# Sliding-window pooling moved from Vector to GpSimd with its own scratch, an earlier release of the norm PSUM bank, and new slot offsets for the rotary stages

A Trainium2 kernel in raw Bass, reviewed for correctness before it was run.

## The reference

~~~python
import math
import jax, jax.numpy as jnp
from jax import lax
import numpy as np
D_MODEL = 2048
BATCH = 1
SEQ = 256
DEPTH = 2
N_META = 16
GRID_W = 64
Q_BLOCK = 128
MIX_WIDTH = D_MODEL
BRANCH_W = MIX_WIDTH // 4
EPS = 1e-6
ROPE_THETA = 500000.0
AXIAL_THETA = 10000.0
A_V_DIM = 128
A_HEADS = BRANCH_W // A_V_DIM
A_QK_DIM = A_V_DIM // 2
A_ROT = A_QK_DIM // 4
B_HEAD_DIM = 128
B_HEADS = BRANCH_W // B_HEAD_DIM
B_KV_HEADS = B_HEADS // 2
C_V_DIM = 128
C_HEADS = BRANCH_W // C_V_DIM
C_NOPE = 128
C_ROPE = 64
C_Q_LORA = 3 * D_MODEL // 16
C_KV_LORA = D_MODEL // 8
POOL_WINDOWS = (2, 4, 8, 16)
D_GROUPS = len(POOL_WINDOWS)
D_GROUP_DIM = BRANCH_W // D_GROUPS
IN_SIZES = (
    A_HEADS * 2 * A_QK_DIM,
    A_HEADS * 2 * A_QK_DIM,
    A_HEADS * A_V_DIM,
    BRANCH_W,
    B_HEADS * B_HEAD_DIM,
    B_KV_HEADS * B_HEAD_DIM,
    B_KV_HEADS * B_HEAD_DIM,
    BRANCH_W,
    C_Q_LORA,
    C_KV_LORA,
    C_ROPE,
    BRANCH_W,
    BRANCH_W,
    BRANCH_W,
)
IN_COLS = sum(IN_SIZES)
kernel_name = 'hybrid_parallel_heads_encoder'
def rms_norm(x, w):
    x32 = x.astype(jnp.float32)
    y = x32 * lax.rsqrt(jnp.mean(x32 * x32, axis=-1, keepdims=True) + EPS)
    return (y * w.astype(jnp.float32)).astype(x.dtype)
def rope_table(pos, dim, theta):
    inv = theta ** (-jnp.arange(0, dim, 2, dtype=jnp.float32) / dim)
    ang = pos.astype(jnp.float32)[:, None] * inv[None, :]
    return jnp.cos(ang), jnp.sin(ang)
def apply_rope(x, cos, sin):
    half = x.shape[-1] // 2
    x1, x2 = x[..., :half], x[..., half:]
    c = cos.astype(x.dtype)
    s = sin.astype(x.dtype)
    return jnp.concatenate([x1 * c - x2 * s, x1 * s + x2 * c], axis=-1)
def softmax32(s, scale):
    return jax.nn.softmax(s.astype(jnp.float32) * scale, axis=-1)
def over_query_blocks(attend, qs):
    meta = tuple(q[:, :N_META] for q in qs)
    def to_blocks(q):
        b, l = q.shape[:2]
        n = (l - N_META) // Q_BLOCK
        return jnp.moveaxis(q[:, N_META:].reshape(b, n, Q_BLOCK, *q.shape[2:]), 1, 0)
    blocks = tuple(to_blocks(q) for q in qs)
    out = lax.map(lambda qb: attend(*qb), blocks)
    out = jnp.moveaxis(out, 0, 1)
    out = out.reshape(out.shape[0], -1, *out.shape[3:])
    return jnp.concatenate([attend(*meta), out], axis=1)
def diff_attention(q_raw, k_raw, v_raw, q_norm_w, k_norm_w, lam_params, subln_w, lambda_init, cos, sin):
    b, l = q_raw.shape[:2]
    q = rms_norm(q_raw.reshape(b, l, A_HEADS, 2, A_QK_DIM), q_norm_w)
    k = rms_norm(k_raw.reshape(b, l, A_HEADS, 2, A_QK_DIM), k_norm_w)
    c, s = cos[:, None, None, :], sin[:, None, None, :]
    q = jnp.concatenate([apply_rope(q[..., :A_ROT], c, s), q[..., A_ROT:]], axis=-1)
    k = jnp.concatenate([apply_rope(k[..., :A_ROT], c, s), k[..., A_ROT:]], axis=-1)
    v = v_raw.reshape(b, l, A_HEADS, A_V_DIM)
    lp = lam_params.astype(jnp.float32)
    lam = jnp.exp(jnp.sum(lp[0] * lp[1])) - jnp.exp(jnp.sum(lp[2] * lp[3])) + lambda_init
    scale = A_QK_DIM ** -0.5
    def attend(qb):
        p = softmax32(jnp.einsum('bqhmd,bkhmd->bhmqk', qb, k), scale)
        w = (p[:, :, 0] - lam * p[:, :, 1]).astype(v.dtype)
        return jnp.einsum('bhqk,bkhd->bqhd', w, v)
    o = over_query_blocks(attend, (q,))
    o = rms_norm(o, subln_w) * (1.0 - lambda_init)
    return o.reshape(b, l, BRANCH_W)
def axial_gqa(q_raw, k_raw, v_raw, q_norm_w, k_norm_w, cos_r, sin_r, cos_c, sin_c):
    b, l = q_raw.shape[:2]
    q = rms_norm(q_raw.reshape(b, l, B_HEADS, B_HEAD_DIM), q_norm_w)
    k = rms_norm(k_raw.reshape(b, l, B_KV_HEADS, B_HEAD_DIM), k_norm_w)
    v = v_raw.reshape(b, l, B_KV_HEADS, B_HEAD_DIM)
    half = B_HEAD_DIM // 2
    def axial(t):
        return jnp.concatenate([
            apply_rope(t[..., :half], cos_r[:, None, :], sin_r[:, None, :]),
            apply_rope(t[..., half:], cos_c[:, None, :], sin_c[:, None, :])], axis=-1)
    q, k = axial(q), axial(k)
    rep = B_HEADS // B_KV_HEADS
    scale = B_HEAD_DIM ** -0.5
    def attend(qb):
        bq, nq = qb.shape[:2]
        qg = qb.reshape(bq, nq, B_KV_HEADS, rep, B_HEAD_DIM)
        p = softmax32(jnp.einsum('bqgrd,bkgd->bgrqk', qg, k), scale).astype(v.dtype)
        return jnp.einsum('bgrqk,bkgd->bqgrd', p, v).reshape(bq, nq, BRANCH_W)
    return over_query_blocks(attend, (q,))
def latent_attention(cq_raw, ckv_raw, kr_raw, q_lat_w, kv_lat_w, w_uq, w_ukv, q_norm_w, k_norm_w, cos, sin):
    b, l = cq_raw.shape[:2]
    c_q = rms_norm(cq_raw, q_lat_w)
    c_kv = rms_norm(ckv_raw, kv_lat_w)
    q = jnp.einsum('blr,rn->bln', c_q, w_uq).reshape(b, l, C_HEADS, C_NOPE + C_ROPE)
    kv = jnp.einsum('blr,rn->bln', c_kv, w_ukv).reshape(b, l, C_HEADS, C_NOPE + C_V_DIM)
    q_nope = rms_norm(q[..., :C_NOPE], q_norm_w[:C_NOPE])
    q_rope = apply_rope(rms_norm(q[..., C_NOPE:], q_norm_w[C_NOPE:]), cos[:, None, :], sin[:, None, :])
    k_nope = rms_norm(kv[..., :C_NOPE], k_norm_w[:C_NOPE])
    v = kv[..., C_NOPE:]
    k_rope = apply_rope(rms_norm(kr_raw, k_norm_w[C_NOPE:]), cos, sin)
    scale = (C_NOPE + C_ROPE) ** -0.5
    def attend(qn, qr):
        s = (jnp.einsum('bqhd,bkhd->bhqk', qn, k_nope).astype(jnp.float32)
             + jnp.einsum('bqhd,bkd->bhqk', qr, k_rope).astype(jnp.float32))
        p = softmax32(s, scale).astype(v.dtype)
        return jnp.einsum('bhqk,bkhd->bqhd', p, v).reshape(qn.shape[0], qn.shape[1], BRANCH_W)
    return over_query_blocks(attend, (q_nope, q_rope))
def multiscale_pool(u, w_group, scale):
    b, l, _ = u.shape
    u32 = u.astype(jnp.float32)
    cs = jnp.concatenate([jnp.zeros((b, 1, BRANCH_W), jnp.float32), lax.cumsum(u32, axis=1)], axis=1)
    t = jnp.arange(l)
    outs = []
    for g, w in enumerate(POOL_WINDOWS):
        lo = jnp.clip(t - w // 2, 0, l)
        hi = jnp.clip(t + w - w // 2, 0, l)
        sl = slice(g * D_GROUP_DIM, (g + 1) * D_GROUP_DIM)
        csg = cs[..., sl]
        cnt = (hi - lo).astype(jnp.float32)[None, :, None]
        mean = (jnp.take(csg, hi, axis=1) - jnp.take(csg, lo, axis=1)) / cnt
        outs.append(mean - u32[..., sl])
    pooled = jnp.stack(outs, axis=2).astype(u.dtype)
    mixed = jnp.einsum('blgc,gcd->blgd', pooled, w_group).reshape(b, l, BRANCH_W)
    return mixed * scale
def hybrid_layer(x, norm_w, w_in, w_out, a_q_norm, a_k_norm, a_lambda, a_subln, b_q_norm, b_k_norm,
                 c_q_lat_norm, c_kv_lat_norm, c_w_uq, c_w_ukv, c_q_norm, c_k_norm, d_w_group, d_scale,
                 lambda_init, tabs):
    cos_a, sin_a, cos_r, sin_r, cos_c, sin_c, cos_m, sin_m = tabs
    h = rms_norm(x, norm_w)
    proj = jnp.einsum('bld,dn->bln', h, w_in)
    split_points = [int(v) for v in np.cumsum(IN_SIZES)[:-1]]
    (aq, ak, av, ag, bq, bk, bv, bg, cq, ckv, ckr, cg, du, dg) = jnp.split(proj, split_points, axis=-1)
    ya = diff_attention(aq, ak, av, a_q_norm, a_k_norm, a_lambda, a_subln, lambda_init, cos_a, sin_a)
    yb = axial_gqa(bq, bk, bv, b_q_norm, b_k_norm, cos_r, sin_r, cos_c, sin_c)
    yc = latent_attention(cq, ckv, ckr, c_q_lat_norm, c_kv_lat_norm, c_w_uq, c_w_ukv, c_q_norm, c_k_norm, cos_m, sin_m)
    yd = multiscale_pool(du, d_w_group, d_scale)
    y = jnp.concatenate([ya * jax.nn.silu(ag), yb * jax.nn.silu(bg),
                         yc * jax.nn.silu(cg), yd * jax.nn.silu(dg)], axis=-1)
    return x + jnp.einsum('bln,nd->bld', y, w_out)
def setup_inputs(seed: int = 0) -> dict:
    key = jax.random.key(seed)
    ks = jax.random.split(key, 24)
    f32 = jnp.float32
    def nrm(k, shape, scale):
        return jax.random.normal(k, shape, f32) * scale
    def gain(k, shape):
        return 1.0 + 0.02 * jax.random.normal(k, shape, f32)
    return {
        'x': nrm(ks[0], (BATCH, SEQ, D_MODEL), 1.0),
        'meta_tokens': nrm(ks[1], (N_META, D_MODEL), 1.0),
        'norm_w': gain(ks[2], (DEPTH, D_MODEL)),
        'w_in': nrm(ks[3], (DEPTH, D_MODEL, IN_COLS), D_MODEL ** -0.5),
        'w_out': nrm(ks[4], (DEPTH, MIX_WIDTH, D_MODEL), MIX_WIDTH ** -0.5),
        'a_q_norm': gain(ks[5], (DEPTH, A_QK_DIM)),
        'a_k_norm': gain(ks[6], (DEPTH, A_QK_DIM)),
        'a_lambda': nrm(ks[7], (DEPTH, 4, A_QK_DIM), 0.1),
        'a_subln': gain(ks[8], (DEPTH, A_V_DIM)),
        'b_q_norm': gain(ks[9], (DEPTH, B_HEAD_DIM)),
        'b_k_norm': gain(ks[10], (DEPTH, B_HEAD_DIM)),
        'c_q_lat_norm': gain(ks[11], (DEPTH, C_Q_LORA)),
        'c_kv_lat_norm': gain(ks[12], (DEPTH, C_KV_LORA)),
        'c_w_uq': nrm(ks[13], (DEPTH, C_Q_LORA, C_HEADS * (C_NOPE + C_ROPE)), C_Q_LORA ** -0.5),
        'c_w_ukv': nrm(ks[14], (DEPTH, C_KV_LORA, C_HEADS * (C_NOPE + C_V_DIM)), C_KV_LORA ** -0.5),
        'c_q_norm': gain(ks[15], (DEPTH, C_NOPE + C_ROPE)),
        'c_k_norm': gain(ks[16], (DEPTH, C_NOPE + C_ROPE)),
        'd_w_group': nrm(ks[17], (DEPTH, D_GROUPS, D_GROUP_DIM, D_GROUP_DIM), D_GROUP_DIM ** -0.5),
        'd_scale': gain(ks[18], (DEPTH, BRANCH_W)),
    }
def reference(x, meta_tokens, norm_w, w_in, w_out, a_q_norm, a_k_norm, a_lambda, a_subln, b_q_norm, b_k_norm,
              c_q_lat_norm, c_kv_lat_norm, c_w_uq, c_w_ukv, c_q_norm, c_k_norm, d_w_group, d_scale):
    b, n_tok, d = x.shape
    rows = n_tok // GRID_W
    l = N_META + n_tok
    h = jnp.concatenate([jnp.broadcast_to(meta_tokens[None].astype(x.dtype), (b, N_META, d)), x], axis=1)
    pos = jnp.arange(l, dtype=jnp.int32)
    cos_a, sin_a = rope_table(pos, A_ROT, ROPE_THETA)
    cos_m, sin_m = rope_table(pos, C_ROPE, ROPE_THETA)
    row_pos = jnp.concatenate([jnp.full((N_META,), -1, jnp.int32),
                               jnp.repeat(jnp.arange(rows, dtype=jnp.int32), GRID_W)])
    col_pos = jnp.concatenate([jnp.arange(N_META, dtype=jnp.int32),
                               jnp.tile(jnp.arange(GRID_W, dtype=jnp.int32), rows)])
    cos_r, sin_r = rope_table(row_pos, B_HEAD_DIM // 2, AXIAL_THETA)
    cos_c, sin_c = rope_table(col_pos, B_HEAD_DIM // 2, AXIAL_THETA)
    tabs = (cos_a, sin_a, cos_r, sin_r, cos_c, sin_c, cos_m, sin_m)
    for i in range(DEPTH):
        lambda_init = 0.8 - 0.6 * math.exp(-0.3 * i)
        h = hybrid_layer(h, norm_w[i], w_in[i], w_out[i], a_q_norm[i], a_k_norm[i], a_lambda[i], a_subln[i],
                         b_q_norm[i], b_k_norm[i], c_q_lat_norm[i], c_kv_lat_norm[i], c_w_uq[i], c_w_ukv[i],
                         c_q_norm[i], c_k_norm[i], d_w_group[i], d_scale[i], lambda_init, tabs)
    return h[:, N_META:]
_drawn_inputs = setup_inputs
def setup_inputs(seed=0):
    import zlib
    import numpy as np
    out = dict(_drawn_inputs(seed))
    spreads = {}
    factors = {'norm_w': 3.504,
     'a_q_norm': 8.0,
     'a_k_norm': 8.0,
     'a_subln': 30.103,
     'b_q_norm': 8.0,
     'b_k_norm': 8.0,
     'c_q_lat_norm': 8.0,
     'c_kv_lat_norm': 8.0,
     'c_q_norm': 8.0,
     'c_k_norm': 8.0,
     'd_scale': 8.0}
    for name, (base, spread) in spreads.items():
        noise = np.random.default_rng([zlib.crc32(name.encode()), seed]).standard_normal(out[name].shape)
        drawn = base * np.exp(spread * noise) if base else spread * noise
        out[name] = __import__('jax').numpy.asarray(drawn.astype(out[name].dtype))
    for name, factor in factors.items():
        out[name] = (out[name] * factor).astype(out[name].dtype)
    return out
~~~

## The kernel before

This version passed the check below.

Parts that the change does not touch are left out, as marked.

~~~python
import math
from contextlib import ExitStack
import numpy as np
from concourse import mybir
D_MODEL, SEQ, DEPTH, N_META, GRID_W = 2048, 256, 2, 16, 64
L = N_META + SEQ
EPS = 1e-6
KT = D_MODEL // 128
CK = 4
CHUNK = CK * 256
N_PAIRS = 23
O_PAIRS = D_MODEL // 256
U_CHUNKS = 5
LEAD_PAIRS = 4
SLOTS = 4 * N_PAIRS + U_CHUNKS + 4 * O_PAIRS
ENTRIES = (SLOTS + 1) // 2
RAW, RING, AHEAD = 3, 4, 3
WARM = 5
K_BLOCKS = [(0, 128), (128, 128), (256, L - 256)]
OFF = dict(aq=0, ak=512, av=1024, ag=1536, bq=2048, bk=2560, bv=2816, bg=3072, cq=3584, ckv=3968,
           ckr=4224, cg=4288, du=4800, dg=5312)
PAIRS = [("cq", 0), ("ckv", 0), ("cqr", 2), ("cg", 0), ("cg", 2), ("du", 0), ("du", 2),
         ("aq", 0), ("ak", 0), ("av", 0), ("ag", 0), ("aq", 2), ("ak", 2), ("av", 2), ("ag", 2),
         ("bk", 0), ("bv", 0), ("bq", 0), ("bg", 0), ("bq", 2), ("bg", 2), ("dg", 0), ("dg", 2)]
PC = dict(norm=0, aq=16, ak=17, sub=18, bq=19, bk=21, cq=23, ckv=26, qn=28, qr=30, kn=31, kr=33, dsc=34)
N_PAR = 38
B_HEAD_AT = (0, 2, 1, 3)
PAIRED = ("bq", "bk", "qn", "kn")
N_MATS = 3 * 128
CC = dict(ident=0, ones=128, halves=256, edge=N_MATS,
          **{name: N_MATS + 64 + L * i
             for i, name in enumerate(("cos_a", "sin_a", "neg_b", "cos_b", "sin_b", "cos_c", "sin_c"))})
N_CONST = N_MATS + 64 + 7 * L
def lambda_init(layer):
    return 0.8 - 0.6 * math.exp(-0.3 * layer)
UP_TILES = (2, 2, 2, 4, 3)
# ... lines 37 to 46 left out
    return [(q, min(128, L - q)) for q in range(q0, L, 128)]
def summed_with(layer, i):
    tiles = query_tiles(layer)
    if tiles[-1][1] < 128 and i >= len(tiles) - 2:
        return len(tiles) - 2, len(tiles) - 1
    return i, i
OUT_ORDER = (0, 2, 1, 3)
FIRST_STEP = {("c", 0): (5, 3), ("c", 2): (7, 3), ("a", 0): (10, 2), ("a", 1): (12, 1), ("a", 2): (14, 1),
              ("a", 3): (16, 1), ("b", 0): (19, -1), ("b", 2): (21, 0)}
GATE_LATER = {("cg", 0): 5, ("cg", 1): 6, ("cg", 2): 0, ("cg", 3): 2, ("ag", 0): 0, ("ag", 1): 2, ("ag", 2): 2,
              ("ag", 3): 1, ("bg", 0): 0, ("bg", 1): 2, ("bg", 2): 0, ("bg", 3): 1, ("dg", 0): 0, ("dg", 1): 2,
              ("dg", 2): 0, ("dg", 3): 1}
def score_steps(layer):
    n = len(query_tiles(layer))
    first = {key: pair_slot(p) + more for key, (p, more) in FIRST_STEP.items()}
    return [(s0 + 2 * i, b, h, i) for (b, h), s0 in first.items() for i in range(n)]
AT_TENSOR = dict(chunk=0.5, score=0.515, lat_stat=0.595, xsum=0.6, rope_stat=0.6, sub_stat=0.6, mix=0.605, pv=0.61,
                 p_turn=0.863, v_turn=1.817)
AT_SCALAR = dict(rope_fin=-0.166, lat_fin=0.07, mix_out=0.09, lat_pre=0.097, sub_fin=0.1, rope_pre=0.62,
                 y_split=0.66, xscale=0.283, sub_pre=0.439, x_out=0.55, p_out=0.56, gate=0.65, s_exp=0.579,
                 lift=0.6, up_out=0.705, up_next=0.715, split=0.71, x_square=0.72, y_gate=0.73, y_lat=0.74, lam_exp=0.793, v_out=1.297)
AT_VECTOR = dict(sq_sum=0.64, lat_sum=0.2, rope_mid=0.25, s_max=-0.418, lam_dot=-0.35, sub_fin=-0.345, rope_fin=-0.34, lat_fin=0.055, head_out=0.17,
                 y_split=0.75, pool=0.266, xscale=0.283, gate=0.7, s_scale=0.491, x_out=0.512, rescale=0.55,
                 x_add=0.614, split=0.71, lam_out=0.82, y_gate=0.76, y_lat=0.72)
MOVED = {**{("lift", l, 3, 0): -0.55 for l in range(DEPTH)}, **{("split", l, 18): -0.98 for l in range(DEPTH)},
         ("split", 1, 56): 0.54, ("lift", 1, 2, 1): 0.49, ("lift", 0, 22, 0): -0.39, ("split", 1, 102): 0.87,
         ("rescale", 0, 20, 1): 1.01, ("split", 1, 101): 0.95}
def make_plan(at_engine):
    plan = []
    def at(slot, stage):
        kind = {"gate": "y_gate", "lat_fin": "y_lat"}.get(stage[1], "y_split") if stage[0] == "y_split" else stage[0]
        kind = "lat_sum" if stage[:2] == ("sq_sum", "lat") else kind
        if kind in at_engine:
            plan.append((slot + at_engine[kind] + MOVED.get(stage, 0), len(plan), stage))
    for n in (0, 1):
        plan += [(-11, 2 * n, ("split_half", n)), (-11, 2 * n + 1, ("x_half", n))]
    for s in range(1, AHEAD + 1):
        plan.append((-10 + 2 * s, 0, ("split", 0, s)))
    plan += [(-5, 0, ("x_first", 0, 1)), (-3, 0, ("x_first", 0, 2)), (2.9, 0, ("x_first", 0, 3))]
    for g in range(DEPTH * SLOTS):
# ... lines 87 to 89 left out
    for l in range(DEPTH):
        g0 = l * SLOTS
        if l == 0:
            for c in range(4):
                at(c + 5, ("x_square", l, c))
            for n in range(3):
                at(n + 7, ("x_add", l, n))
            for n, stage in enumerate(("lam_dot", "lam_exp", "lam_out")):
                at(10 + n, (stage, l))
        at(g0 + (2 if l else 10), ("xsum", l))
# ... lines 100 to 182 left out
def build(nc, xt, w_stream, params, lam_rows, consts, out):
    F32, F32R = mybir.dt.float32, mybir.dt.float32r
    ALU, ACT, AX = mybir.AluOpType, mybir.ActivationFunctionType, mybir.AxisListType
    ctx = ExitStack()
    def sb(name, shape, dt=F32):
        return ctx.enter_context(nc.sbuf_tensor(name, shape, dt))
    def bank(name):
        return ctx.enter_context(nc.psum_tensor(name, [128, 512], F32))
    def sem(name):
        return ctx.enter_context(nc.semaphore(name))
# ... lines 193 to 195 left out
    x = sb("x", [128, KT, L])
    h_hi = sb("h_hi", [128, KT, L], F32R)
    h_lo = sb("h_lo", [128, KT, L], F32R)
    y_hi = sb("y_hi", [128, KT, L], F32R)
    y_lo = sb("y_lo", [128, KT, L], F32R)
    con = sb("con", [128, N_CONST])
    par = sb("par", [128, DEPTH * N_PAR])
    q_st = sb("q_st", [128, 4, L])
    k_st = sb("k_st", [128, 4, L])
    v_st = sb("v_st", [128, 3, 4 * 128])
    g_st = sb("g_st", [128, 4, L])
    c_st = sb("c_st", [128, 8, L])
    row = sb("row", [128, 2, L + 16])
    sq = sb("sq", [128, 4, L])
    qw = sb("qw", [128, 2, L])
    rn = sb("rn", [128, L])
    tab = sb("tab", [128, 2, L + 16])
    ta, tb = tab[:, 0, :], tab[:, 1, :]
    gate_e = c_st[:, 4, :]
    pooled = sb("pooled", [128, L])
    probs = sb("probs", [128, 2, 2, L])
    p_t = sb("p_t", [128, 2, 3, 144])
    acc = pooled
    rinv = sb("rinv", [128, L])
    d_w = sb("d_w", [128, 4 * 128])
    yt = sb("yt", [128, 2 * 144])
    stat = sb("stat", [128, 8])
    lam_in = v_st[:, 0, 0:DEPTH * 256]
    lam_sum = sb("lam_sum", [128, DEPTH * 2])
    neg_lam = sb("neg_lam", [128, DEPTH])
    sub_w = sb("sub_w", [128, DEPTH])
    eps_c = sb("eps_c", [128, 1])
    one_c = sb("one_c", [128, 1])
    dense = [bank("dense0"), bank("dense1")]
    norm_ps, swap_ps = bank("norm_ps"), bank("swap_ps")
    s_ps = [bank("s_ps0"), bank("s_ps1")]
    t_ps, o_ps = bank("t_ps"), bank("o_ps")
    def const(name, n=L):
        return con[:, CC[name]:CC[name] + n]
    ident, ones, halves = const("ident", 128), const("ones", 128), const("halves", 128)
    def pcol(l, name, i=0):
        c = l * N_PAR + PC[name] + i
        return par[:, c:c + 1]
    LATENT = {"cq": (0, 3), "ckv": (3, 2)}
    SCALE = {"a": 64 ** -0.5, "b": 128 ** -0.5, "c": 192 ** -0.5}
# ... lines 241 to 252 left out
    def pair_view(t, n):
        w = max(n, 128)
        return t[:, 0:2 * w].rearrange("p (m q) -> p m q", m=2)[:, :, 0:n]
    s_const, s_par, s_lam, s_dw = sem("s_const"), sem("s_par"), sem("s_lam"), sem("s_dw")
    s_x = [sem(f"s_x{i}") for i in range(4)]
    s_first = [sem(f"s_first{i}") for i in range(4)]
    s_half, s_x_half = sem("s_half"), sem("s_x_half")
    half_hi, half_lo, warm_zero = sem("half_hi"), sem("half_lo"), sem("warm_zero")
    s_tab = sem("s_tab")
    s_raw = [sem(f"s_raw{i}") for i in range(RAW)]
    s_stored = sem("s_stored")
    hi_ready, lo_ready, chunk_done = sem("hi_ready"), sem("lo_ready"), sem("chunk_done")
    tile_done = sem("tile_done")
    lifted = sem("lifted")
    scaled = sem("scaled")
    up_taken = sem("up_taken")
    xt_taken = sem("xt_taken")
    sq_x = sem("sq_x")
    h_hi_ready, h_ready = sem("h_hi_ready"), sem("h_ready")
    acc_ready = sem("acc_ready")
    pre_done, stat_done, rn_ready, fin_done = sem("pre_done"), sem("stat_done"), sem("rn_ready"), sem("fin_done")
    turned_v, v_ready = sem("turned_v"), sem("v_ready")
    gate_exp, gate_done = sem("gate_exp"), sem("gate_done")
    pooled_ready, mixed_ps, mixed = sem("pooled_ready"), sem("mixed_ps"), sem("mixed")
    scores_ready, bias_ready, exp_done, w_ready = (sem("scores_ready"), sem("bias_ready"),
                                                   sem("exp_done"), sem("w_ready"))
    turned_p, pt_ready, pv_done, o_taken = sem("turned_p"), sem("pt_ready"), sem("pv_done"), sem("o_taken")
    y_hi_done, y_ready = sem("y_hi_done"), sem("y_ready")
    act_own, dve_own = sem("act_own"), sem("dve_own")
    lam_ready, lam_exp = sem("lam_ready"), sem("lam_exp")
    tails_zero = sem("tails_zero")
    summed, rotated = sem("summed"), sem("rotated")
    def up_tiles(c):
        return UP_TILES[c]
    def up_no(c, j):
        return sum(up_tiles(i) for i in range(c)) + j + 1
    def chunk_size(s):
        kind, a, _ = chunk_kind(0, s)
        return 768 if kind == "up" and a < 3 else CHUNK
    def chunk_kind(l, s):
        if l == 0 and s < 8:
            return "in", s % 2, s // 2
        u0 = pair_slot(3) + 4
        if u0 <= s < u0 + U_CHUNKS:
            return "up", s - u0, 0
        if s >= pair_slot(N_PAIRS):
            n = s - pair_slot(N_PAIRS)
            return ("out", n % 2, n // 2) if n < 8 else ("out", *divmod(n, 4))
        return ("in", *divmod(s - (U_CHUNKS if s > u0 else 0), 4))
    u_end = pair_slot(3) + 4 + U_CHUNKS
    def entry(l, s):
# ... lines 304 to 392 left out
    def swap_taken_value(stage):
        if stage[0] == "v_turn":
            return v_no[stage[1:4]]
        return 4 * stage[1] + stage[2] + 1
    def scaled_of(l, kind, i):
        if kind == "kr":
            return n_scaled[(l, "cqr", 2, 1)]
# ... lines 400 to 513 left out
    def _(sp):
# ... lines 515 to 524 left out
        for e in range(2, DEPTH * ENTRIES):
# ... lines 526 to 531 left out
            if e % ENTRIES == 0 and e:
                l = e // ENTRIES
                sp.wait_ge(mixed_ps, 4 * l)
                sp.dma_start(d_w[:, :], consts[:, N_CONST + 512 * l:N_CONST + 512 * l + 512]).then_inc(s_dw, 16)
            sp.dma_start(raw[:, e % RAW, :], w_stream[e, :, :]).then_inc(s_raw[e % RAW], 16)
            if e == 2:
                sp.dma_start(x[:, 12:16, :], xt[:, 12:16, :]).then_inc(s_x[3], 16)
            if e == 5:
                sp.dma_start(lam_in, lam_rows).then_inc(s_lam, 16)
                sp.dma_start(con[:, 0:N_MATS], consts[:, 0:N_MATS]).then_inc(s_const, 16)
            if e == 6:
                sp.dma_start(con[:, N_MATS:N_CONST], consts[:, N_MATS:N_CONST]).then_inc(s_tab, 16)
                sp.dma_start(d_w[:, :], consts[:, N_CONST:N_CONST + 512]).then_inc(s_dw, 16)
        q0 = first_query(DEPTH - 1)
# ... lines 546 to 550 left out
    def _(pe):
# ... lines 552 to 559 left out
        def bank_for(tile):
            if tile in side:
# ... lines 562 to 564 left out
                elif j == 0:
                    pe.wait_ge(rn_ready, 1 + max(n for st, n in norm_order.items() if st[1] == l))
                else:
                    last = [st for st in swap_list if st[1] == l][-1]
# ... lines 569 to 574 left out
        def chunk(l, s):
# ... lines 576 to 578 left out
            if g == 0:
                first_chunk(hi, lo).then_inc(chunk_done, 1)
                return
            pe.wait_ge(lo_ready, g + 1)
# ... lines 583 to 604 left out
            mm.then_inc(chunk_done, 1)
        def first_chunk(hi, lo):
            for k in range(CK):
                if k == 0:
# ... lines 609 to 612 left out
                for j in (0, 1):
                    c = 256 * k + 128 * j
                    mm = three(dense[j][:, 0:L], hi[:, c:c + 128], lo[:, c:c + 128],
                               h_hi[:, k, :], h_lo[:, k, :], k == 0, False)
            return mm
        def up_chunk(l, c, hi, lo):
            if c == 0:
                pe.wait_ge(y_ready, y_count[(l, "cq")])
# ... lines 621 to 623 left out
            for j in range(up_tiles(c)):
                ps = bank_for(tile_no[(l, "up", c, j)])
                if c < 3:
                    for k in range(3):
                        w = slice(256 * k + 128 * j, 256 * k + 128 * j + 128)
                        mm = three(ps[:, 0:L - q0], hi[:, w], lo[:, w],
                                   y_hi[:, k, q0:L], y_lo[:, k, q0:L], k == 0, k == 2)
                elif c == 3:
                    for k in range(2):
                        w = slice(512 * k + 128 * j, 512 * k + 128 * j + 128)
                        mm = three(ps[:, 0:L], hi[:, w], lo[:, w],
                                   y_hi[:, 3 + k, :], y_lo[:, 3 + k, :], k == 0, k == 1)
                else:
                    t, n = K_BLOCKS[j]
                    for k in range(2):
                        w = slice(512 * k, 512 * k + 512)
                        mm = three(ps[0:n, :], y_hi[:, 3 + k, t:t + n], y_lo[:, 3 + k, t:t + n],
                                   hi[:, w], lo[:, w], k == 0, k == 1)
                if j < up_tiles(c) - 1:
                    mm.then_inc(tile_done, 1)
            return mm
        def norm_free(*stage):
            n = norm_order[stage]
            if n:
                pe.wait_ge(rn_ready, n)
        def swap_free(*stage):
            n = swap_order[stage]
            if n:
                prev = swap_list[n - 1]
                pe.wait_ge(takes_swap[prev[0]], swap_taken_value(prev))
        def xsum(l):
            pe.wait_ge(acc_ready, 1 + KT * l)
            pe.wait_ge(s_const, 16)
            norm_free("xsum", l)
            nc.tensor.matmul(norm_ps[:, 0:L], ones, acc[:, :], start=True, stop=True).then_inc(stat_done, 1)
        def rope_stat(l, key, i):
            t0 = rope_from(l, key)
            if key in PAIRED:
                pe.wait_ge(summed, sum_no[("rope", l, key, i)])
            else:
                pe.wait_ge(pre_done, pre_no[("rope_pre", l, key, i)])
            norm_free("rope_stat", l, key, i)
            sums = nc.tensor.matmul(norm_ps[:, t0:L], halves, sq[:, 2 * parity("rope_stat", l, key, i), t0:L],
                                    start=True, stop=True)
            sums.then_inc(stat_done, 1)
        def lat_stat(l, key):
            pe.wait_ge(summed, sum_no[("lat", l, key)])
            norm_free("lat_stat", l, key)
            nc.tensor.matmul(norm_ps[:, 0:L], ones, sq[:, 0 if key == "cq" else 1, :],
                             start=True, stop=True).then_inc(stat_done, 1)
        def v_turn(l, kind, i, j):
            pe.wait_ge(scaled, scaled_of(l, kind, i))
            swap_free("v_turn", l, kind, i, j)
            for b, (t, n) in enumerate(K_BLOCKS):
                mm = nc.tensor.transpose(swap_ps[0:n, 128 * b:128 * b + 128], row[:, j, 8 + t:8 + t + n], ident)
            mm.then_inc(turned_v, 1)
        def mix(l, g):
            pe.wait_ge(pooled_ready, 4 * l + g + 1)
            if g == 0:
                pe.wait_ge(s_dw, 16 * (l + 1))
            swap_free("mix", l, g)
            nc.tensor.matmul(swap_ps[:, 0:L], d_w[:, 128 * g:128 * g + 128], pooled[:, :],
                             start=True, stop=True).then_inc(mixed_ps, 1)
        def score(l, n):
            _, branch, h, i = score_steps(l)[n]
            q, nq = query_tiles(l)[i]
            k = step_no[(l, n)]
            for key, hh in needs_of(branch, h):
                pe.wait_ge(fin_done, fin_no[("rope_fin", l, key, hh)])
            if k:
                pe.wait_ge(exp_done, 2 * k)
# ... lines 695 to 751 left out
    def _(act):
        own = [0]
        def link(ins):
            own[0] += 1
            ins.then_inc(act_own, 1)
            act.wait_ge(act_own, own[0])
        def signal(ins, which, n):
            ins.then_inc(which, 1)
            act.wait_ge(which, n)
        def setup(_):
# ... lines 762 to 808 left out
        def lift(l, p, j):
# ... lines 810 to 816 left out
            else:
                prev = previous_row(l, p)
                if prev:
# ... lines 820 to 823 left out
                    elif pk == "du":
                        act.wait_ge(pooled_ready, 4 * prev[0] + i + 1)
                    elif pk in ("bq", "bk"):
                        act.wait_ge(rotated, mid_no[(prev[0], pk, pi // 2)])
                    elif pk[1] == "g":
                        act.wait_ge(gate_done, gate_no[("gate", prev[0], pk, i, j)])
            signal(nc.scalar.activation(tile_place(l, p, j), ps[:, 0:L - tile_from(l, kind, j)], ACT.Copy), lifted,
                   scaled_no[(l, p, j)])
# ... lines 832 to 848 left out
        def buffers_free(*stage):
# ... lines 850 to 852 left out
            if fins:
                act.wait_ge(fin_done, fins)
        def rope_pre(l, key, i, j):
            branch, width = rope[key]
            t0 = rope_from(l, key)
            if key in ("bq", "bk"):
                for t in (0, 1):
                    act.wait_ge(scaled, scaled_of(l, key, 2 * i + t))
            elif key not in ("qn", "kn", "qr"):
                act.wait_ge(scaled, scaled_of(l, key, i))
            buffers_free("rope_stat", l, key, i)
            half = parity("rope_stat", l, key, i)
            if key in PAIRED:
                signal(nc.scalar.activation(sq[:, 2 * half:2 * half + 2, t0:L], pair_source(key, i)[:, :, t0:L],
                                            ACT.Square), pre_done, pre_no[("rope_pre", l, key, i)])
                return
            src = rope_source(key, i, j)[:, t0:L]
            square = nc.scalar.activation(sq[:, 2 * half, t0:L], src, ACT.Square)
            if branch:
                link(square)
                square = nc.scalar.activation(qw[:, half, t0:L], src, ACT.Copy, scale=pcol(l, key))
            signal(square, pre_done, pre_no[("rope_pre", l, key, i)])
        def lat_pre(l, key):
            k0, n = LATENT[key]
            act.wait_ge(scaled, scaled_no[(l, 2, 0) if key == "cq" else (l, 1, 1)])
            if key == "cq":
                buffers_free("lat_stat", l, key)
            else:
                act.wait_ge(summed, sum_no[("lat", l, "cq")])
            first = 0 if key == "cq" else 1
            signal(nc.scalar.activation(sq[:, first:first + n, :], c_st[:, k0:k0 + n, :], ACT.Square), pre_done,
                   pre_no[("lat_pre", l, key)])
        def sub_pre(l, n):
            t0 = first_query(l)
            act.wait_ge(pv_done, sums_before[step_no[(l, n)] + 1])
            buffers_free("sub_stat", l, n)
            signal(nc.scalar.activation(sq[:, 2 * parity("sub_stat", l, n), t0:L], o_ps[:, t0:L], ACT.Square), pre_done,
                   pre_no[("sub_pre", l, n)])
        def inverse_root(stat_stage, fin_stage, width, t0, out_):
            n = norm_order[stat_stage]
            act.wait_ge(stat_done, n + 1)
            if fins_before[fin_stage]:
                act.wait_ge(fin_done, fins_before[fin_stage])
            link(nc.scalar.activation(rn[:, t0:L], norm_ps[:, t0:L], ACT.Ln, scale=1.0 / width, bias=eps_c[:, 0:1]))
            signal(nc.scalar.activation(out_, rn[:, t0:L], ACT.Exp, scale=-0.5), rn_ready, n + 1)
        def xscale(l):
            if l:
                act.wait_ge(scaled, 2 * N_PAIRS * l)
            inverse_root(("xsum", l), ("xscale", l), D_MODEL, 0, rinv[:, :])
        def rope_fin(l, key, i):
            t0 = rope_from(l, key)
            inverse_root(("rope_stat", l, key, i), ("rope_fin", l, key, i), rope[key][1], t0, rn[:, t0:L])
        def lat_fin(l, key):
            k0, n = LATENT[key]
            inverse_root(("lat_stat", l, key), ("lat_fin", l, key), 128 * n, 0, rn[:, :])
        def sub_fin(l, n):
            t0 = first_query(l)
            inverse_root(("sub_stat", l, n), ("sub_fin", l, n), 128, t0, rn[:, t0:L])
        def y_split(*source):
            n, out_, src, ready = y_tile(*source)
            l = source[1]
            act.wait_ge(*ready)
            if source[0] != "lat_fin":
                act.wait_ge(chunk_done, SLOTS * l + u_end)
            elif l:
                act.wait_ge(chunk_done, SLOTS * l)
            signal(nc.scalar.activation(out_(y_hi), src, ACT.Copy), y_hi_done, n)
        def gate(l, kind, i, j):
            t0 = gate_from(l)
            n = gate_no[("gate", l, kind, i, j)]
            act.wait_ge(scaled, scaled_of(l, kind, i))
            act.wait_ge(y_ready, y_count[(l, "ckv")])
            if n > 1:
                act.wait_ge(gate_done, n - 1)
            e = gate_e[:, t0:L]
            link(nc.scalar.activation(e, row[:, j, 8 + t0:8 + L], ACT.Exp, scale=-1.0))
            link(nc.scalar.activation(e, e, ACT.Ln, bias=one_c[:, 0:1]))
            signal(nc.scalar.activation(e, e, ACT.Exp, scale=-1.0), gate_exp, n)
        def v_out(l, kind, i):
            act.wait_ge(turned_v, v_no[(l, kind, i)])
# ... lines 933 to 938 left out
            signal(nc.scalar.activation(v_st[0:16, 2, c], swap_ps[0:16, 256:384], ACT.Copy), v_ready,
                   v_no[(l, kind, i)])
        def mix_out(l, g):
            n = 4 * l + g + 1
            act.wait_ge(mixed_ps, n)
            act.wait_ge(y_ready, y_count[(l, "ckv")])
            signal(nc.scalar.activation(c_st[:, g, :], swap_ps[:, 0:L], ACT.Copy, scale=pcol(l, "dsc", g)), mixed, n)
# ... lines 946 to 982 left out
    def _(dve):
        own = [0]
        def link(ins):
            own[0] += 1
            ins.then_inc(dve_own, 1)
            dve.wait_ge(dve_own, own[0])
        def signal(ins, which, n):
            ins.then_inc(which, 1)
            dve.wait_ge(which, n)
        def setup(_):
# ... lines 993 to 1013 left out
        def x_add(l, n):
# ... lines 1015 to 1020 left out
            signal(nc.vector.tensor_tensor(acc[:, :], a[:, 0, :], a[:, 1, :], ALU.add), acc_ready, 1)
        def lam_dot(_):
            dve.wait_ge(s_lam, 16)
            for l in range(DEPTH):
# ... lines 1025 to 1071 left out
        def rescale(l, p, j):
            dve.wait_ge(lifted, scaled_no[(l, p, j)])
            out_ = tile_place(l, p, j)
            dve.wait_ge(rn_ready, norm_order[("xsum", l)] + 1)
            signal(nc.vector.tensor_tensor(out_, out_, rinv[:, tile_from(l, PAIRS[p][0], j):L], ALU.mult), scaled,
                   scaled_no[(l, p, j)])
        def sq_sum(what, l, key, i=None):
            n = sum_no[(what, l, key) if i is None else (what, l, key, i)]
            if what == "lat":
                dve.wait_ge(pre_done, pre_no[("lat_pre", l, key)])
                if key == "cq":
                    link(nc.vector.tensor_tensor(sq[:, 1, :], sq[:, 1, :], sq[:, 2, :], ALU.add))
# ... lines 1084 to 1088 left out
            t0, half = rope_from(l, key), parity("rope_stat", l, key, i)
            dve.wait_ge(pre_done, pre_no[("rope_pre", l, key, i)])
            a, b = sq[:, 2 * half, t0:L], sq[:, 2 * half + 1, t0:L]
            signal(nc.vector.tensor_tensor(a, a, b, ALU.add), summed, n)
        def rope_mid(l, key, i):
            t0 = rope_from(l, key)
            n = L - t0
# ... lines 1096 to 1105 left out
        def pair_fin(l, key, i):
            t0 = rope_from(l, key)
            out_ = pair_target(key, i)[:, :, t0:L]
            dve.wait_ge(rn_ready, norm_order[("rope_stat", l, key, i)] + 1)
            if key in ("bq", "bk"):
                last = nc.vector.tensor_tensor(out_, out_, twice(rn[:, t0:L], L - t0), ALU.mult)
# ... lines 1112 to 1117 left out
            signal(last, fin_done, fin_no[("rope_fin", l, key, i)])
        def rope_fin(l, key, i):
            if key in PAIRED:
                pair_fin(l, key, i)
# ... lines 1122 to 1125 left out
            if branch:
                half = parity("rope_stat", l, key, i)
                cos, sin = const("cos_" + branch)[:, t0:L], const("sin_" + branch)[:, t0:L]
                apart = 8 if branch == "a" else 16
                dve.wait_ge(pre_done, pre_no[("rope_pre", l, key, i)])
                link(nc.vector.stream_shuffle(ta[:, t0:L], qw[:, half, t0:L], [d ^ apart for d in range(32)]))
                link(nc.vector.tensor_tensor(ta[:, t0:L], ta[:, t0:L], sin, ALU.mult))
                link(nc.vector.tensor_tensor(tb[:, t0:L], qw[:, half, t0:L], cos, ALU.mult))
                link(nc.vector.tensor_tensor(tb[:, t0:L], tb[:, t0:L], ta[:, t0:L], ALU.add))
                if branch == "a":
                    free = store_free(l, branch, key[-1], i)
                    if free:
                        dve.wait_ge(scores_ready, free)
            dve.wait_ge(rn_ready, norm_order[("rope_stat", l, key, i)] + 1)
            last = nc.vector.tensor_tensor(out_, tb[:, t0:L], rn[:, t0:L], ALU.mult)
            signal(last, fin_done, fin_no[("rope_fin", l, key, i)])
        def y_split(*source):
            n, out_, src, _ = y_tile(*source)
            dve.wait_ge(y_hi_done, n)
            signal(nc.vector.tensor_tensor(out_(y_lo), src, out_(y_hi).bitcast(F32), ALU.subtract), y_ready, n)
        def lat_fin(l, key):
            k0, n = LATENT[key]
            dve.wait_ge(rn_ready, norm_order[("lat_stat", l, key)] + 1)
            for k in range(k0, k0 + n):
                ins = nc.vector.scalar_tensor_tensor(c_st[:, k, :], c_st[:, k, :], pcol(l, key, k - k0), rn[:, :],
                                                     ALU.mult, ALU.mult)
                if k < k0 + n - 1:
                    link(ins)
            signal(ins, fin_done, fin_no[("lat_fin", l, key)])
        def sub_fin(l, n):
            h = score_steps(l)[n][2]
            t0 = first_query(l)
            dve.wait_ge(rn_ready, norm_order[("sub_stat", l, n)] + 1)
            signal(nc.vector.scalar_tensor_tensor(ta[:, t0:L], o_ps[:, t0:L], sub_w[:, l:l + 1], rn[:, t0:L],
                                                  ALU.mult, ALU.mult), o_taken, o_before[step_no[(l, n)]] + 1)
            signal(nc.vector.tensor_tensor(yt[:, t0:L], ta[:, t0:L], g_st[:, h, t0:L], ALU.mult), fin_done,
                   fin_no[("sub_fin", l, n)])
        def head_out(l, n):
            _, b, h, i = score_steps(l)[n]
            q, nq = summed_tile(l, i)
            k = step_no[(l, n)]
            dve.wait_ge(pv_done, sums_before[k + 1])
            signal(nc.vector.tensor_tensor(pair_view(yt, nq), pair_view(o_ps, nq), g_st[:, h:h + 2, q:q + nq],
                                           ALU.mult), o_taken, o_before[k] + 1)
        def gate(l, kind, i, j):
            t0 = gate_from(l)
            n = gate_no[("gate", l, kind, i, j)]
            g = row[:, j, 8 + t0:8 + L]
            e = gate_e[:, t0:L]
            dve.wait_ge(gate_exp, n)
            if kind != "dg":
                signal(nc.vector.tensor_tensor(g_st[:, i, t0:L], g, e, ALU.mult), gate_done, n)
                return
            link(nc.vector.tensor_tensor(ta[:, t0:L], g, e, ALU.mult))
            dve.wait_ge(mixed, 4 * l + i + 1)
            signal(nc.vector.tensor_tensor(c_st[:, i, t0:L], ta[:, t0:L], c_st[:, i, t0:L], ALU.mult), gate_done, n)
        def pool(l, g, j):
            u = row[:, j, :]
            wide = L + 16
            link(nc.vector.tensor_tensor(ta[:, 1:wide], u[:, 0:wide - 1], u[:, 1:wide], ALU.add))
            src, dst, lo, hi, step = ta, tb, 1, wide, 1
            for _ in range(g):
                link(nc.vector.tensor_tensor(dst[:, lo + step:hi - step], src[:, lo:hi - 2 * step],
                                             src[:, lo + 2 * step:hi], ALU.add))
                lo, hi, step = lo + step, hi - step, 2 * step
                src, dst = dst, src
            edge = con[:, CC["edge"] + 16 * g:CC["edge"] + 16 * g + 16]
            link(nc.vector.tensor_tensor(src[:, 8:16], src[:, 8:16], edge[:, 0:8], ALU.mult))
            link(nc.vector.tensor_tensor(src[:, L:L + 8], src[:, L:L + 8], edge[:, 8:16], ALU.mult))
            n = 4 * l + g
            if n:
                dve.wait_ge(mixed_ps, n)
            signal(nc.vector.scalar_tensor_tensor(pooled[:, :], src[:, 8:8 + L], 1.0 / (2 << g), u[:, 8:8 + L],
                                                  ALU.mult, ALU.subtract), pooled_ready, n + 1)
        def s_max(l, n):
            k = step_no[(l, n)]
            _, b, h, i = score_steps(l)[n]
            nq = query_tiles(l)[i][1]
            dve.wait_ge(scores_ready, k + 1)
            for m in (0, 1):
                link(nc.vector.reduce_max(stat[0:nq, m:m + 1], s_ps[m][0:nq, 0:L], AX.X))
            signal(nc.vector.tensor_scalar(stat[0:nq, 2:4], stat[0:nq, 0:2], -SCALE[b], None, ALU.mult),
                   bias_ready, k + 1)
        def s_scale(l, n):
            k = step_no[(l, n)]
            _, b, h, i = score_steps(l)[n]
            nq = query_tiles(l)[i][1]
            dve.wait_ge(exp_done, 2 * k + 2)
            link(nc.vector.reciprocal(stat[0:nq, 6:8], stat[0:nq, 4:6]))
            p = [probs[0:nq, k % 2, m, :] for m in (0, 1)]
            if b == "a":
                link(nc.vector.tensor_tensor(stat[0:nq, 7:8], stat[0:nq, 7:8], neg_lam[0:nq, l:l + 1], ALU.mult))
                link(nc.vector.tensor_scalar(p[1], p[1], stat[0:nq, 7:8], None, ALU.mult))
                last = nc.vector.scalar_tensor_tensor(p[0], p[0], stat[0:nq, 6:7], p[1], ALU.mult, ALU.add)
            else:
                link(nc.vector.tensor_scalar(p[0], p[0], stat[0:nq, 6:7], None, ALU.mult))
                last = nc.vector.tensor_scalar(p[1], p[1], stat[0:nq, 7:8], None, ALU.mult)
            signal(last, w_ready, k + 1)
        run = dict(setup=setup, split_half=split_half, x_half=x_half, x_first=x_first, x_add=x_add, lam_dot=lam_dot, lam_out=lam_out,
                   x_out=x_out, split=split, rescale=rescale, sq_sum=sq_sum, rope_mid=rope_mid, rope_fin=rope_fin,
                   lat_fin=lat_fin, sub_fin=sub_fin, head_out=head_out, y_split=y_split, gate=gate, pool=pool,
                   s_max=s_max, s_scale=s_scale)
        waited = [False]
        for stage, *what in vector_plan:
            if stage in ("rope_mid", "rope_fin") and not waited[0]:
                dve.wait_ge(s_tab, 16)
                waited[0] = True
            if stage in run:
                run[stage](*what)
    ctx.close()
C_TURN = [16 * h + 32 * t + d for h in (0, 1) for t in (0, 1) for d in range(16)]
def constants():
    def table(pos, dim, theta):
        inv = np.float32(theta) ** (-np.arange(0, dim, 2, dtype=np.float32) / np.float32(dim))
        ang = (pos.astype(np.float32)[:, None] * inv[None, :].astype(np.float32)).astype(np.float32)
        c, s = np.cos(ang.astype(np.float64)).T, np.sin(ang.astype(np.float64)).T
        return np.concatenate([c, c]), np.concatenate([-s, s])
    out = np.zeros((128, N_CONST), np.float32)
    def put(name, a):
        out[:, CC[name]:CC[name] + a.shape[1]] = a
    pos = np.arange(L)
    rot = 16
    c, s = table(pos, rot, 500000.0)
    cos_a, sin_a = np.ones((128, L)), np.zeros((128, L))
    for m in (0, 64):
        cos_a[m:m + rot], sin_a[m:m + rot] = c, s
    put("cos_a", cos_a)
    put("sin_a", sin_a)
    rows = np.concatenate([np.full(N_META, -1), np.repeat(np.arange(SEQ // GRID_W), GRID_W)])
    cols = np.concatenate([np.arange(N_META), np.tile(np.arange(GRID_W), SEQ // GRID_W)])
# ... lines 1256 to 1264 left out
    put("ones", np.ones((128, 128)))
    put("halves", (i[:, None] // 64 == i[None, :] // 64).astype(np.float32))
    t = np.concatenate([np.arange(8), np.arange(L - 8, L)])
    for g in range(4):
        w = 2 << g
        n = np.clip(t + w - w // 2, 0, L) - np.clip(t - w // 2, 0, L)
        out[:, CC["edge"] + 16 * g:CC["edge"] + 16 * g + 16] = w / n.astype(np.float64)
    return out
B_HALVES = [list(range(a, a + 32)) + list(range(a + 64, a + 96)) for a in (0, 32)]
def pack_weights(w_in, w_out, uq, ukv):
    stream = np.zeros((DEPTH * ENTRIES, 128, 2, CHUNK), w_in.dtype)
    for l in range(DEPTH):
        wi = w_in[l].reshape(KT, 128, -1)
        wo = w_out[l].reshape(KT, 128, -1)[[0, 1, 2, 3] + [4 + h for h in B_HEAD_AT] + list(range(8, KT))]
        n = l * 2 * ENTRIES
        def add(block):
            nonlocal n
            b = block.transpose(1, 0, 2).reshape(128, -1)
# ... lines 1283 to 1339 left out
def kernel(**inputs):
# ... lines 1341 to 1353 left out
    args = [nc.dram_tensor(f"{n}_dram", a.shape, mybir.dt.from_np(a.dtype), kind="ExternalInput").ap()
            for n, a in arrays.items()]
    out = nc.dram_tensor("out_dram", (128, KT, SEQ), mybir.dt.float32, kind="ExternalOutput").ap()
# ... lines 1357 to 1361 left out
~~~

## The change

The change takes the multiscale pooling chain off the Vector engine and runs it on the idle GpSimd engine in a new scratch buffer `slide`, so Vector has more time for rope, softmax and gating. The norm bank is handed back to TensorE once the `Ln` has read it, through a new semaphore `norm_taken`, without waiting for the `Exp`. The slot offsets of ScalarE's `rope_fin` and Vector's `rope_mid` are retuned to suit the lighter Vector queue.

~~~diff
--- before.py
+++ after.py
@@ -61,12 +61,12 @@
     first = {key: pair_slot(p) + more for key, (p, more) in FIRST_STEP.items()}
     return [(s0 + 2 * i, b, h, i) for (b, h), s0 in first.items() for i in range(n)]
 AT_TENSOR = dict(chunk=0.5, score=0.515, lat_stat=0.595, xsum=0.6, rope_stat=0.6, sub_stat=0.6, mix=0.605, pv=0.61,
                  p_turn=0.863, v_turn=1.817)
-AT_SCALAR = dict(rope_fin=-0.166, lat_fin=0.07, mix_out=0.09, lat_pre=0.097, sub_fin=0.1, rope_pre=0.62,
+AT_SCALAR = dict(rope_fin=-0.39, lat_fin=0.07, mix_out=0.09, lat_pre=0.097, sub_fin=0.1, rope_pre=0.62,
                  y_split=0.66, xscale=0.283, sub_pre=0.439, x_out=0.55, p_out=0.56, gate=0.65, s_exp=0.579,
                  lift=0.6, up_out=0.705, up_next=0.715, split=0.71, x_square=0.72, y_gate=0.73, y_lat=0.74, lam_exp=0.793, v_out=1.297)
-AT_VECTOR = dict(sq_sum=0.64, lat_sum=0.2, rope_mid=0.25, s_max=-0.418, lam_dot=-0.35, sub_fin=-0.345, rope_fin=-0.34, lat_fin=0.055, head_out=0.17,
+AT_VECTOR = dict(sq_sum=0.64, lat_sum=0.2, rope_mid=0.8, s_max=-0.418, lam_dot=-0.35, sub_fin=-0.345, rope_fin=-0.34, lat_fin=0.055, head_out=0.17,
                  y_split=0.75, pool=0.266, xscale=0.283, gate=0.7, s_scale=0.491, x_out=0.512, rescale=0.55,
                  x_add=0.614, split=0.71, lam_out=0.82, y_gate=0.76, y_lat=0.72)
 MOVED = {**{("lift", l, 3, 0): -0.55 for l in range(DEPTH)}, **{("split", l, 18): -0.98 for l in range(DEPTH)},
          ("split", 1, 56): 0.54, ("lift", 1, 2, 1): 0.49, ("lift", 0, 22, 0): -0.39, ("split", 1, 102): 0.87,
@@ -210,8 +210,9 @@
     qw = sb("qw", [128, 2, L])
     rn = sb("rn", [128, L])
     tab = sb("tab", [128, 2, L + 16])
     ta, tb = tab[:, 0, :], tab[:, 1, :]
+    slide = sb("slide", [128, 2, L + 16])
     gate_e = c_st[:, 4, :]
     pooled = sb("pooled", [128, L])
     probs = sb("probs", [128, 2, 2, L])
     p_t = sb("p_t", [128, 2, 3, 144])
@@ -281,8 +282,9 @@
     act_own, dve_own = sem("act_own"), sem("dve_own")
     lam_ready, lam_exp = sem("lam_ready"), sem("lam_exp")
     tails_zero = sem("tails_zero")
     summed, rotated = sem("summed"), sem("rotated")
+    norm_taken, gp_own = sem("norm_taken"), sem("gp_own")
     def up_tiles(c):
         return UP_TILES[c]
     def up_no(c, j):
         return sum(up_tiles(i) for i in range(c)) + j + 1
@@ -644,9 +646,9 @@
             return mm
         def norm_free(*stage):
             n = norm_order[stage]
             if n:
-                pe.wait_ge(rn_ready, n)
+                pe.wait_ge(norm_taken, n)
         def swap_free(*stage):
             n = swap_order[stage]
             if n:
                 prev = swap_list[n - 1]
@@ -892,9 +894,10 @@
             n = norm_order[stat_stage]
             act.wait_ge(stat_done, n + 1)
             if fins_before[fin_stage]:
                 act.wait_ge(fin_done, fins_before[fin_stage])
-            link(nc.scalar.activation(rn[:, t0:L], norm_ps[:, t0:L], ACT.Ln, scale=1.0 / width, bias=eps_c[:, 0:1]))
+            signal(nc.scalar.activation(rn[:, t0:L], norm_ps[:, t0:L], ACT.Ln, scale=1.0 / width, bias=eps_c[:, 0:1]),
+                   norm_taken, n + 1)
             signal(nc.scalar.activation(out_, rn[:, t0:L], ACT.Exp, scale=-0.5), rn_ready, n + 1)
         def xscale(l):
             if l:
                 act.wait_ge(scaled, 2 * N_PAIRS * l)
@@ -1178,26 +1181,8 @@
                 return
             link(nc.vector.tensor_tensor(ta[:, t0:L], g, e, ALU.mult))
             dve.wait_ge(mixed, 4 * l + i + 1)
             signal(nc.vector.tensor_tensor(c_st[:, i, t0:L], ta[:, t0:L], c_st[:, i, t0:L], ALU.mult), gate_done, n)
-        def pool(l, g, j):
-            u = row[:, j, :]
-            wide = L + 16
-            link(nc.vector.tensor_tensor(ta[:, 1:wide], u[:, 0:wide - 1], u[:, 1:wide], ALU.add))
-            src, dst, lo, hi, step = ta, tb, 1, wide, 1
-            for _ in range(g):
-                link(nc.vector.tensor_tensor(dst[:, lo + step:hi - step], src[:, lo:hi - 2 * step],
-                                             src[:, lo + 2 * step:hi], ALU.add))
-                lo, hi, step = lo + step, hi - step, 2 * step
-                src, dst = dst, src
-            edge = con[:, CC["edge"] + 16 * g:CC["edge"] + 16 * g + 16]
-            link(nc.vector.tensor_tensor(src[:, 8:16], src[:, 8:16], edge[:, 0:8], ALU.mult))
-            link(nc.vector.tensor_tensor(src[:, L:L + 8], src[:, L:L + 8], edge[:, 8:16], ALU.mult))
-            n = 4 * l + g
-            if n:
-                dve.wait_ge(mixed_ps, n)
-            signal(nc.vector.scalar_tensor_tensor(pooled[:, :], src[:, 8:8 + L], 1.0 / (2 << g), u[:, 8:8 + L],
-                                                  ALU.mult, ALU.subtract), pooled_ready, n + 1)
         def s_max(l, n):
             k = step_no[(l, n)]
             _, b, h, i = score_steps(l)[n]
             nq = query_tiles(l)[i][1]
@@ -1222,17 +1207,49 @@
                 last = nc.vector.tensor_scalar(p[1], p[1], stat[0:nq, 7:8], None, ALU.mult)
             signal(last, w_ready, k + 1)
         run = dict(setup=setup, split_half=split_half, x_half=x_half, x_first=x_first, x_add=x_add, lam_dot=lam_dot, lam_out=lam_out,
                    x_out=x_out, split=split, rescale=rescale, sq_sum=sq_sum, rope_mid=rope_mid, rope_fin=rope_fin,
-                   lat_fin=lat_fin, sub_fin=sub_fin, head_out=head_out, y_split=y_split, gate=gate, pool=pool,
+                   lat_fin=lat_fin, sub_fin=sub_fin, head_out=head_out, y_split=y_split, gate=gate,
                    s_max=s_max, s_scale=s_scale)
         waited = [False]
         for stage, *what in vector_plan:
             if stage in ("rope_mid", "rope_fin") and not waited[0]:
                 dve.wait_ge(s_tab, 16)
                 waited[0] = True
             if stage in run:
                 run[stage](*what)
+    @block.gpsimd
+    def _(gp):
+        own = [0]
+        def link(ins):
+            own[0] += 1
+            ins.then_inc(gp_own, 1)
+            gp.wait_ge(gp_own, own[0])
+        def pool(l, g, j):
+            u = row[:, j, :]
+            pa, pb = slide[:, 0, :], slide[:, 1, :]
+            wide = L + 16
+            gp.wait_ge(scaled, scaled_of(l, "du", g))
+            link(nc.gpsimd.tensor_tensor(pa[:, 1:wide], u[:, 0:wide - 1], u[:, 1:wide], ALU.add))
+            src, dst, lo, hi, step = pa, pb, 1, wide, 1
+            for _ in range(g):
+                link(nc.gpsimd.tensor_tensor(dst[:, lo + step:hi - step], src[:, lo:hi - 2 * step],
+                                             src[:, lo + 2 * step:hi], ALU.add))
+                lo, hi, step = lo + step, hi - step, 2 * step
+                src, dst = dst, src
+            edge = con[:, CC["edge"] + 16 * g:CC["edge"] + 16 * g + 16]
+            link(nc.gpsimd.tensor_tensor(src[:, 8:16], src[:, 8:16], edge[:, 0:8], ALU.mult))
+            link(nc.gpsimd.tensor_tensor(src[:, L:L + 8], src[:, L:L + 8], edge[:, 8:16], ALU.mult))
+            n = 4 * l + g
+            if n:
+                gp.wait_ge(mixed_ps, n)
+            link(nc.gpsimd.tensor_scalar(src[:, 8:8 + L], src[:, 8:8 + L], 1.0 / (2 << g), None, ALU.mult))
+            nc.gpsimd.tensor_tensor(pooled[:, :], src[:, 8:8 + L], u[:, 8:8 + L], ALU.subtract).then_inc(pooled_ready, 1)
+            gp.wait_ge(pooled_ready, n + 1)
+        gp.wait_ge(s_tab, 16)
+        for stage, *what in vector_plan:
+            if stage == "pool":
+                pool(*what)
     ctx.close()
 C_TURN = [16 * h + 32 * t + d for h in (0, 1) for t in (0, 1) for d in range(16)]
 def constants():
     def table(pos, dim, theta):
~~~

## The check

The check is the build for the chip, then a run in the instruction-level simulator with its race detector on. The run must end, and the outputs must be finite and agree with the reference within bounds. The ways it can end:

A. it passes
B. a data race: two accesses to the same memory (SBUF, PSUM or DRAM) that nothing orders, a PSUM bank conflict among them
C. a semaphore race: a wait that different increments can meet, or an increment or clear that is not ordered with a wait and can change what the wait sees
D. deadlock or hang: instructions wait on each other for ever, whether the build finds the cycle, the simulator stops, or the run times out
E. NaN or inf turns up in an output or on the way
F. wrong values: finite, but they differ from the reference by more than the check allows
G. a read of memory that was never written or still holds another tile's data, or an access out of bounds
H. the build refuses the kernel: no space, an operand or instruction that the hardware rules do not allow, or a check of the builder such as low-precision accumulation
I. the chip stops the program with an error

## The review, before the run

**`row` into the pool.** ScalarE's `lift` writes a `du` tile, Vector's `rescale` scales it in place and increments `scaled`. GpSimd opens with `gp.wait_ge(scaled, scaled_of(l, "du", g))`, which replaces the Vector program order together with `signal`'s wait on `rescale` that used to protect the read. The next `lift` into that row already waits for `pooled_ready >= 4 * prev[0] + i + 1`, and GpSimd's last read of `u` carries that increment. The zeroed tails come from an elided setup. The old pool had no wait of its own for them, so they were ordered before Vector reached it. They should reach GpSimd through `scaled`.

**`pooled`, which is also `acc`.** This alias is the risky buffer, because its writers now sit on two engines.
- Layer 0: `x_add` writes `acc`, `xsum` reads it, then `stat_done`, `rn_ready`, `rescale` and `scaled` lead to GpSimd's first write.
- Between pools: `gp.wait_ge(mixed_ps, n)` holds the write until `mix` number n has read.
- Layer 0 to layer 1: Vector's `dg` gate waits for `mixed >= 4`, which follows `mixed_ps` and `pooled_ready`. An output tile needs that gate's result, so `x_out` cannot overwrite `acc` early.
- Layer 1: `scaled` for its `du` tiles needs `rn_ready` of `xsum(1)`, so `acc` has been read.

**GpSimd against itself.** The GPSIMD Engine Reference says consecutive Pool instructions are not a barrier between its cores. Every step but the last goes through `link`, which increments `gp_own` and waits. The last step waits for `pooled_ready`, so the next pool cannot overwrite `slide` early. Counts per layer are 4+5+6+7 = 22 links, so 44 over two layers, and 8 pool increments in order. Only GpSimd increments either semaphore.

**Indices and initialisation.** `pa[:, 1:288]` is written first. For g=1 the output is 2:287 from 1:286 and 3:288, 285 columns each. For g=3 the valid range is 8:281, which covers both edge slices (8:16 and 272:280) and the final 8:280. The edge table arrives under `s_tab`, which GpSimd waits for. No operand is in PSUM.

**Numerics.** The fused multiply-subtract becomes two fp32 steps. The factor 1/(2<<g) is a power of two, so the split is harmless.

**`norm_ps`.** In the code shown, its norm results are read only by the `Ln` in `inverse_root`, and that instruction now increments `norm_taken`. The nth norm waits for n, the same number it used on `rn_ready`. `rn` stays guarded by `fins_before`, and Vector still waits for `rn_ready`. The side-tile path keeps its own stronger wait on `rn_ready`.

**Order of norms on ScalarE.** `rope_fin` at -0.39 still falls before `lat_fin` at 0.07, `sub_fin` at 0.1 and `xscale` at 0.283 of the same slot, and after those of the slot before. With whole base slots, the `norm_taken` counts therefore keep matching `norm_order`.

**Space.** The visible buffers plus rings inferred from their shapes come to about 207.6 kB per partition. `slide` adds 2304 B, giving about 209.9 kB. The SBUF page gives about 208 KiB usable (212,992 B). That is close, but it fits.

**Least trusted: the two offsets.** ScalarE's `rope_fin` now sits at 0.61 of the previous slot, ahead of `rope_pre` (0.62), `gate` and `up_out` (0.705). It would hang if its own `rope_pre` were one slot earlier, or if the PE work before its `rope_stat` needed a same-slot `up_out`. Vector's `rope_mid` at 0.8 would fall behind its `rope_fin` (0.66) if their base slots were one apart. `pair_fin` would then scale stale data, and `rope_mid` would race with the scores.

The base slots are elided. A two-slot pre-to-fin distance with `rope_mid` in the `rope_pre` slot fits both numbers. The order becomes `sq_sum` 0.64, `rope_mid` 0.8, then `rope_fin` at 1.66, while ScalarE goes from `rope_pre` 0.62 to `rope_fin` 1.61. Putting the critical `sq_sum` ahead of `rope_mid` is also a sensible reason for the move. The next pair's `lift`, which waits for `rotated`, should come well after, since pairs are four slots apart.

Chances: A 74%, B 7%, C 2%, D 8%, E 1%, F 4%, G 1%, H 3%, I 0%.

Forecast: A

## The result

The version passed the check. It also gave the right result on a Trainium2 chip.

## An earlier try

An earlier version of this change failed with a data race:

~~~text
RaceCondition: Single-core race (core 0)
WRITE(slide) without proper synchronization with prior op READ(slide) which is Pool instruction #10, but this WRITE is only synchronized with Pool instructions through #9.
Prior Instruction I-14070 :  PL TensorTensor wait:S[gp_own]>=4 out=[dt.float32@pooled_set:[[272, 128], [1, 272]]] in=[dt.float32@slide_set+8:[[576, 128], [1, 272]], dt.float32@row_set+8:[[576, 128], [1, 272]]] op=AluOpType.subtract  update:S[pooled_ready]++1
Current Instruction I-14072 :  PL TensorTensor wait:S[scaled]>=12 out=[dt.float32@slide_set+1:[[576, 128], [1, 287]]] in=[dt.float32@row_set+288:[[576, 128], [1, 287]], dt.float32@row_set+289:[[576, 128], [1, 287]]] op=AluOpType.add  update:S[gp_own]++1
~~~

From that version to this one:

~~~diff
--- before.py
+++ after.py
@@ -1238,18 +1238,19 @@
                 src, dst = dst, src
             edge = con[:, CC["edge"] + 16 * g:CC["edge"] + 16 * g + 16]
             link(nc.gpsimd.tensor_tensor(src[:, 8:16], src[:, 8:16], edge[:, 0:8], ALU.mult))
             link(nc.gpsimd.tensor_tensor(src[:, L:L + 8], src[:, L:L + 8], edge[:, 8:16], ALU.mult))
             n = 4 * l + g
             if n:
                 gp.wait_ge(mixed_ps, n)
             link(nc.gpsimd.tensor_scalar(src[:, 8:8 + L], src[:, 8:8 + L], 1.0 / (2 << g), None, ALU.mult))
             nc.gpsimd.tensor_tensor(pooled[:, :], src[:, 8:8 + L], u[:, 8:8 + L], ALU.subtract).then_inc(pooled_ready, 1)
+            gp.wait_ge(pooled_ready, n + 1)
         gp.wait_ge(s_tab, 16)
         for stage, *what in vector_plan:
             if stage == "pool":
                 pool(*what)
     ctx.close()
 C_TURN = [16 * h + 32 * t + d for h in (0, 1) for t in (0, 1) for d in range(16)]
 def constants():
     def table(pos, dim, theta):
         inv = np.float32(theta) ** (-np.arange(0, dim, 2, dtype=np.float32) / np.float32(dim))
~~~

## Which parts matter

Each of these was run through the same check:

- the change without its part at lines 1182 to 1199 (from `def pool(l, g, j):`) of the kernel before: passed the check

## Why

**`slide` between one pool and the next.** The four window sums of a layer reuse the same two scratch rows. The last read of `src` is the subtract into `pooled`, which increments `pooled_ready` and not `gp_own`. The `link` chain therefore does not cover it.

The ordering line is `gp.wait_ge(pooled_ready, n + 1)`. The earlier try lacked only that line, and the race detector refused it. Its prior instruction waits for `gp_own>=4`. With g = 0 a pool makes 1 + 0 + 2 + 1 = 4 links, so this is the subtract of the first pool. The refused write, `slide_set+1`, is the first add of the next pool, reading `row` from offset 288 (j = 1).

The wait `gp.wait_ge(mixed_ps, n)` does depend on that subtract, through `mix`. It comes too late in the next pool, after the adds and edge multiplies have already written `slide`.

**`row`.** While pooling ran on Vector, `rescale` preceded it in the same queue, and `signal` made Vector wait for its completion. GpSimd has no such order, so `gp.wait_ge(scaled, scaled_of(l, "du", g))` supplies it. On the way out, `lift` waits for `act.wait_ge(pooled_ready, 4 * prev[0] + i + 1)`, and that increment sits on GpSimd's last read of the row. Without the `scaled` wait, the adds could read a tile that is unscaled or still being written (not run).

**The edge table.** `edge` lies in columns from `N_MATS` on, which the DMA under `s_tab` loads. Vector takes that wait once, before its first rope stage. GpSimd takes its own `gp.wait_ge(s_tab, 16)`. A wait on `s_const` would cover only columns 0 to `N_MATS` (not run).

**`pooled`, also `acc`.** In layer 0, `x_add` and `rescale` share Vector's queue. `rescale` waits for the `rn_ready` that follows `xsum`, and GpSimd waits for `scaled`, so the matmul has read `acc` before the first pool writes it. Between pools, `mixed_ps` holds the subtract until the previous `mix` has read. The way back to `acc` for layer 1 lies in code that is left out.

**`norm_ps`.** For the next norm, the bank is released when `Ln` has read it. `signal(..., norm_taken, n + 1)` also replaces the `link` between `Ln` and the `Exp` that reads its result, so one semaphore serves both purposes. It has one producer. `rn` keeps its own guards: `fins_before` before the `Ln`, and `rn_ready` for Vector. Had `norm_free` changed and `Ln` kept `link`, TensorE would wait for ever at its first norm with n above 0 (not run).

**Offsets.** ScalarE's other norm stages sit at 0.07, 0.1 and 0.283, or -0.717 when the last is counted from the slot before. Moving `rope_fin` from -0.166 to -0.39 stays between -0.717 and 0.07. With whole base slots, the order of norms, and so the `norm_taken` values, does not change.

**What the evidence does not settle.** The base slots of `rope_mid` and `rope_fin` are left out. The pass shows that these offsets work; how much further they could move was not run. Neither offset, nor `norm_taken`, was put back alone. The run that kept Vector's old `def pool` shows only that the definition is inert, since `pool=pool` had already left `run`.

## On a chip

This version also gave the right result on a Trainium2 chip, so its values are not left open, but nothing shown gives its speed. The SBUF page says a Vector instruction with two SBUF inputs contends with a GpSimd instruction that reads SBUF, so pooling may still delay Vector. Whether the earlier try would have gone wrong on silicon was not run: the stale read that the GPSIMD Engine Reference reports concerns partitions written by a different core, while these operands stay on the same partitions.

## The review in hindsight

The forecast was right. The deciding step was "The last step waits for `pooled_ready`, so the next pool cannot overwrite `slide` early." The review saw that the subtract is the one GpSimd instruction outside `link` and found the line that closes the gap. The earlier try failed at exactly that place.

The review also traced orders that the pool now gets from waits: `scaled` for the row, `s_tab` for the edge table, and the `mixed_ps` and `xsum` chains for `pooled`. Its index ranges and link counts agree with the code.

It placed the least trust in the two slot offsets, whose base slots are left out, and reasoned from a fit of the numbers. It said so and kept 8% on a hang. The pass agrees with that fit without proving the two-slot distance it supposed.

## What to carry to other kernels

When a chain of instructions moves to another engine, list every order that the old engine's queue gave together with its waits on its own completions, and find the wait that replaces each: producer, constant table, aliased buffer, next reader. In a loop that reuses scratch, check the last instruction of a trip first, because if it increments a different semaphore from the rest, the trip's own chain does not cover its reads. A wait later in the next trip does not help if the scratch has been written before it: the earlier try waited for `mixed_ps` and still raced.
